# A change to a kernel

A Trainium2 kernel in raw Bass. Each change is traced through the code before it is run; then its result is given, and at the end why.

## The inputs

From the reference program:

~~~python
D_MODEL = 1024
BATCH = 1
SEQ = 256
DEPTH = 2
DEC_BATCH = 1
DEC_SEQ = 64
PAST_LEN = 512
CHUNK = 64
EPS = 1e-6
NEG_INF = -1e30
POOL_WINDOWS = (2, 4, 8, 16)
POOL_GROUPS = 4
POOL_GROUP_DIM = D_MODEL // 8
POOL_WIDTH = POOL_GROUPS * POOL_GROUP_DIM
POOL_HIST = 16 - 1
SWA_HEADS = 8
SWA_KV_HEADS = 2
SWA_HEAD_DIM = 64
SWA_GROUP = SWA_HEADS // SWA_KV_HEADS
SWA_WIDTH = SWA_HEADS * SWA_HEAD_DIM
SWA_KV_WIDTH = SWA_KV_HEADS * SWA_HEAD_DIM
WINDOW = 128
WINDOW_CHUNKS = WINDOW // CHUNK
BAND = WINDOW + CHUNK
NUM_BUCKETS = 32
MAX_DISTANCE = 128
MLA_HEADS = 8
MLA_NOPE_DIM = 64
MLA_ROPE_DIM = 32
MLA_QK_DIM = MLA_NOPE_DIM + MLA_ROPE_DIM
MLA_V_DIM = 64
MLA_Q_LORA = 384
MLA_KV_LORA = 256
MLA_WIDTH = MLA_HEADS * MLA_V_DIM
ROPE_THETA = 10000.0
Q_BLOCK = 128
N_BRANCH = 3
D_FF = -(-8 * D_MODEL // (3 * 256)) * 256
OFF_SWA_Q = POOL_WIDTH
OFF_SWA_K = OFF_SWA_Q + SWA_WIDTH
OFF_SWA_V = OFF_SWA_K + SWA_KV_WIDTH
OFF_MLA_Q = OFF_SWA_V + SWA_KV_WIDTH
~~~

## The kernel

This version passes the check below. Parts that the changes do not touch are left out, as marked.

~~~python
import math
from contextlib import ExitStack
import concourse.bass as bass
import numpy as np
from concourse import mybir
F32 = mybir.dt.float32
F32R = mybir.dt.float32r
ALU = mybir.AluOpType
ACT = mybir.ActivationFunctionType
AX = mybir.AxisListType
ds = bass.ds
DEPTH, D, SEQ, DEC, PAST = 2, 1024, 256, 64, 512
T = SEQ + DEC
KC = D // 128
DFF = 2816
FC = DFF // 128
EPS = 1e-6
CHUNK, WINDOW, BAND = 64, 128, 192
MH, QK, NOPE, ROPE = 8, 96, 64, 32
ROWS = NOPE + 2 * ROPE
NKEY = SEQ + DEC + PAST
KP = NKEY // 2
SK = (DEC + PAST) // 2
KB = -(-NKEY // 128)
POOLS = (2, 4, 8, 16)
HIST = 15
FULLW = HIST + SEQ + HIST + DEC
MSCALE = 1.0 / math.sqrt(QK)
U_KVK, U_KVV, U_KV, U_KR, U_QL, U_POOL, U_SK, U_SV, U_SQ, U_PW, U_QUP, U_GATE, U_MERGE, U_OUT, U_FFN, U_DOWN = (
    0, 1, 2, 4, 5, 8, 12, 13, 14, 18, 19, 22, 46, 58, 66, 110)
NU = 132
RING = 4
LEAD = 3
EARLY = 7
WARM = 4
T_KV, T_KR, T_QL, T_POOL, T_SK, T_SV, T_SQ, T_TV, T_PY, T_Q, T_ATT, T_MERGE, T_FFN = (
    0, 2, 3, 6, 10, 11, 12, 16, 18, 22, 30, 71, 87)
NT = 131
QT = 6
ITEMS, SW_ITEMS = 9, 5
BR_GATES = 12
def gate_unit(g):
    return U_GATE + (g if g < BR_GATES else BR_GATES + 3 * (g - BR_GATES))
def branch_unit(b, r):
    return U_GATE + BR_GATES + 3 * r + 1 + b
def gate_tile(g):
    if g < BR_GATES:
        return T_ATT + g + (0 if g < 2 else (g - 2) // 2)
    return T_ATT + BR_GATES + SW_ITEMS + 6 * (g - BR_GATES)
def branch_tile(b, m):
    return T_ATT + BR_GATES + SW_ITEMS + 6 * (m // 2) + 1 + 2 * b + m % 2
def item_tile(i):
    return T_ATT + (4 + 3 * i if i < SW_ITEMS else BR_GATES + SW_ITEMS + 6 * (i - SW_ITEMS) + 5)
N_KV, N_Q, N_SWK, NNORM = 0, 1, 2, 3
NSTAT = NNORM + 2
C_MIX, C_FFN, C_PS, C_SWQ, C_SWK, C_MQ, C_MKV, C_GQ, C_GK, C_SINK, NPAR = 0, 8, 16, 20, 21, 22, 25, 27, 28, 29, 33
S_COR, S_EPS, S_OWN, NCS = 384, 448, 450, 452
K_ONES, K_BLK, K_ID, K_TAB, K_COR, K_EPS, K_ROW, K_NEG, NCST = 0, 128, 256, 384, 704, 768, 770, 898, 962
TABLE = ((0, 0, 64, 32), (0, 32, 64, 32), (0, 96, 64, 32), (1, 32, 96, 32),
         (1, 0, 112, 16), (1, 16, 96, 16), (1, 64, 112, 16), (1, 80, 96, 16))
CACHED = 4
KEY0 = (320, 448, 576, 704, 0, 128, 192)
VSLOT = (3, 4, 5, 6, 0, 1, 2)
HALF = 64
LATENTS = (((0, 128), (128, 256), (256, PAST)), ((0, 128), (128, PAST)))
CKV0 = (0, 5)
def fresh(kb):
    return slice(0 if kb < KB - 1 else HALF, 128)
def stored(u):
    l, r = divmod(u, NU)
    return l * NU + (r + 6 if r < 2 else r - 2 if r < 8 else r)
VBLK = (0, 64, 128, 256, 320)
PCHUNK = ((1, 256, 0), (0, 192, 640), (0, 0, 768), (1, 0, 1024))
TURNED = (0, 640, 768, 1024, 896, 1152)
SWA = [(0, 64, 0, 0, None), (0, 128, 0, 0, None), (0, 192, 0, 1, 0), (64, 192, 1, 2, 1), (256, 192, 3, 4, 2)]
# ... lines 76 to 97 left out
        self.cache_kr = sem("cache_kr")
# ... lines 99 to 113 left out
        self.kr_turned = sem("kr_turned")
# ... lines 115 to 121 left out
        self.k_square = sem("k_square")
        self.k_ssq = sem("k_ssq")
        self.k_std = sem("k_std")
        self.k_recip = sem("k_recip")
        self.kn_ready = sem("kn_ready")
        self.kn_rope = sem("kn_rope")
        self.v_ready = sem("v_ready")
        self.kt_full = sem("kt_full")
        self.kt_act = sem("kt_act")
        self.kt_dve = sem("kt_dve")
# ... lines 132 to 148 left out
        self.kr_ready = sem("kr_ready")
# ... lines 150 to 166 left out
        self.half_k = sem("half_k")
        self.half_v = sem("half_v")
        self.half_sum = sem("half_sum")
# ... lines 170 to 201 left out
def trunk(nc, w_all, x_in, par_in, cst_in, rb_in, oh_in, lat_in, kr_in, swk_in, swv_in, hist_in,
          y_out, lat_out, kr_out, k_out, v_out, pool_out, scratch):
    base = [(nc.sbuf_base + 63) // 64 * 64]
    def at(name, shape, dt, offset):
        return nc.alloc_sbuf_tensor_at(name, shape, dt, offset=offset)
    def size(shape):
        return int(np.prod(shape[1:])) * 4
    def sb(name, shape, dt=F32):
        t = at(name, shape, dt, base[0])
        base[0] += (size(shape) + 31) // 32 * 32
        return t
    X = sb("X", [128, KC, T])
    AH = sb("AH", [128, KC, T], F32R)
    AL = sb("AL", [128, KC, T], F32R)
    raw = sb("raw", [128, RING, 1024])
    rW = base[0]
    WH = sb("WH", [128, RING, 1024], F32R)
    WF = at("WF", [128, KC, 64], F32, rW + U_KR % RING * 4096)
    WL = sb("WL", [128, RING, 1024], F32R)
    rstd = sb("rstd", [128, T])
    ssum = sb("ssum", [128, T])
    bias = sb("bias", [128, 4, BAND])
# ... lines 224 to 233 left out
    kgain = sb("kgain", [128, 1])
    sink2 = sb("sink2", [128, 4])
    r0 = base[0]
    yPH = sb("yPH", [128, 4, T], F32R)
    yPL = sb("yPL", [128, 4, T], F32R)
    SQ = at("SQ", [128, 4, T], F32, r0)
    sqw = at("sqw", [128, 2, 5, 128], F32, r0)
    krt = at("krt", [128, 3, T], F32, r0 + 4 * T * 4)
# ... lines 242 to 244 left out
    Kt = sb("Kt", [ROWS, MH, NKEY])
    V = sb("V", [128, 7, 512])
    rQ = base[0]
    Q = sb("Q", [ROWS, MH, T])
# ... lines 249 to 253 left out
    Kn = at("Kn", [128, 2, MH, ROWS], F32, rz)
    sqn = at("sqn", [128, 2, 512], F32, rz + 2 * MH * ROWS * 4)
    Vs = sb("Vs", [128, 5, 128])
    kT = sb("kT", [128, 448])
    qsr = at("qsr", [128, 4, T], F32, rQ)
    Ks = at("Ks", [128, 512], F32, rQ)
    Vt = at("Vt", [128, 512], F32, rQ + 512 * 4)
    both = at("both", [128, 2, 128], F32R, rQ + 7 * T * 4)
    kvr = at("kvr", [128, 2, T], F32, rQ)
# ... lines 263 to 266 left out
    BH = at("BH", [128, KC, T], F32R, r1)
    BL = at("BL", [128, KC, T], F32R, r1 + KC * T * 4)
# ... lines 269 to 274 left out
    G = sb("G", [128, 16, T])
# ... lines 276 to 291 left out
    WKH = at("WKH", [128, 2, 1024], F32R, o)
    WKL = at("WKL", [128, 2, 1024], F32R, o + 8192)
# ... lines 294 to 296 left out
    vT = at("vT", [128, 448], F32, o + (4 * FULLW + 6 * T) * 4)
    assert (4 * FULLW + 6 * T + 448) * 4 <= 16384
    o += 16384
    krT = at("krT", [128, NKEY], F32, o)
    brel = at("brel", [8, 256], F32, o)
    o += NKEY * 4
    stdk = at("stdk", [128, 2, T], F32, o + 2 * KP * 4)
    sqm = at("sqm", [128, 4, T], F32, o)
    krn = at("krn", [128, KB, ROPE], F32, o)
    krs = at("krs", [128, KB, ROPE], F32, o + KB * ROPE * 4)
    ssq = at("ssq", [128, KB, MH], F32, o + 2 * KB * ROPE * 4)
    rk = at("rk", [128, KB, MH], F32, o + 2 * KB * ROPE * 4 + KB * MH * 4)
    krm = at("krm", [128, 2, KB], F32, o + 2 * KB * ROPE * 4 + 2 * KB * MH * 4)
# ... lines 310 to 318 left out
    psum = nc.alloc_psum_tensor("psum", [128, 8, 512], F32)
    s = Signals(nc.alloc_semaphore)
    raw_ready = [nc.alloc_semaphore(f"raw_ready{i}") for i in range(RING)]
    DVE_STEPS, POOL_STEPS = 44, 12
    def tbank(t):
        return 4 + t % 4
    def kbank(kb):
        return 4 + 2 * (kb % 2)
    def sbank(idx):
        return (2, 2, 2, 3, 0)[idx]
    def home(u):
        r = u % NU
        return (WKH[:, r, :], WKL[:, r, :]) if r < U_KV else (WH[:, u % RING, :], WL[:, u % RING, :])
    def col(c, l, rows=slice(0, 128), n=1):
        return par[rows, ds(l * NPAR + c, n)]
    onesR, blkR = flat[:, 0:128], flat[:, 128:256]
    ones, blk = onesR.bitcast(F32), blkR.bitcast(F32)
    ident = cst[:, K_ID:K_ID + 128]
# ... lines 337 to 340 left out
    def used(l, u):
# ... lines 342 to 366 left out
        return s.tile_full, l * NT + t + 1
    def qup_pieces(u, src, dst):
        for name in ("rope", "plain"):
            q0 = 2 * (u - U_QUP)
# ... lines 371 to 391 left out
                        t = (h // 2 - 2 if u == U_QUP + 2 else 1) * 3 + c
                        d_ = dst[:, u % RING, t * 128:(t + n) * 128].rearrange("p (c m) -> p c m", c=n)
                        yield d_[:, :, 64 * (h % 2):64 * (h % 2) + 64], s_[:, :, 0:NOPE]
    def even_bank(i):
        return 3 if i < SW_ITEMS - 1 else tbank(item_tile(i) + 1)
    def window_out(i, tp):
        b = tbank(item_tile(i))
        out = psum[:, b, tp * 128:tp * 128 + 128] if SWA[i][4] is None else psum[:, (even_bank(i), b)[tp], 0:128]
        return out.rearrange("p (h q) -> p h q", h=2)
# ... lines 401 to 403 left out
    def _(sp):
# ... lines 405 to 411 left out
        for row, at_row in ((96, 80), (112, 64)):
            sp.dma_start(gains[row:row + 16], gain_pairs[at_row:at_row + 16]).then_inc(s.gains_in, 16)
        sp.dma_start(ckv[:, :, T + 256:NKEY], lat[:, :, 256:PAST]).then_inc(s.cache_lat[2], 16)
        sp.dma_start(X[:, 0:2, :], x_in[:, 0:2, :]).then_inc(s.x_in[0], 16)
        sp.dma_start(raw[:, 2, :], w_all[stored(2)]).then_inc(raw_ready[2], 16)
# ... lines 417 to 465 left out
    def _(pe):
        mm = nc.tensor.matmul
        def products(out, slot, c0, cols, high, low, first, last):
            mm(out, WH[:, slot, c0:c0 + cols], high, start=first, stop=False)
            mm(out, WH[:, slot, c0:c0 + cols], low, start=False, stop=False)
            return mm(out, WL[:, slot, c0:c0 + cols], high, start=False, stop=last)
        def open_tile(l, t):
            if t in (T_KR, T_QL):
                pe.wait_ge(s.v_ready if t % 2 else s.kn_ready, l * KB + CACHED)
            elif T_POOL <= t < T_POOL + 4:
                pe.wait_ge(s.v_ready if t % 2 else s.kn_ready, l * KB + KB - (1 if t < T_POOL + 2 else 0))
            elif t in (T_Q + 5, T_Q + MH, T_Q + MH + 1):
                pe.wait_ge(s.q_plain, 4 * l + {T_Q + 5: 1, T_Q + MH: 3, T_Q + MH + 1: 4}[t])
            elif t >= 4:
                pe.wait_ge(s.tile_free, l * NT + t - 3)
        def dense(l, u, t, between=None):
            open_tile(l, t)
            pe.wait_ge(s.split_ready, l * NU + u + 1)
            out = psum[:, tbank(t), 0:T]
            for k in range(KC):
                if k == KC // 2 and between is not None:
                    between()
                last = products(out, u % RING, k * 128, 128, AH[:, k, :], AL[:, k, :], k == 0, k == KC - 1)
            last.then_inc(s.tile_full, 1)
        def latent_sum(l):
            b = stat_bank(l, N_KV + 1)
            pe.wait_ge(s.kv_sum, l + 1)
            mm(psum[:, b, 0:T], ones, SQ[:, 0, :], start=True, stop=True).then_inc(s.stat_full, 1)
# ... lines 494 to 510 left out
        def stat_bank(l, idx):
            if idx >= 4:
                pe.wait_ge(s.std_ready, l * NSTAT + idx - 3)
            return sbank(idx)
        def split_sum(b, mat):
            mm(psum[:, b, 0:T], mat, sumH[:], start=True, stop=False)
            mm(psum[:, b, 0:T], mat, sumL[:], start=False, stop=True).then_inc(s.stat_full, 1)
        def stat_one(l, n, sem, value, mat):
            b = stat_bank(l, n + 1)
            pe.wait_ge(sem, value)
            split_sum(b, mat)
# ... lines 522 to 534 left out
        def turn_rope(l, part):
            if part == 0:
                pe.wait_ge(s.id_in, 16)
                pe.wait_ge(s.cache_kr, 16 * l + 16)
                pe.wait_ge(s.kr_zero, 2)
            else:
                pe.wait_ge(s.kr_ready, l + 1)
                pe.wait_ge(s.brel_copied, 1)
            for n, kb in enumerate(((0, 1, 2, 3), (4, 5, 6))[part]):
                last = nc.tensor.transpose(psum[:, 3, n * 128:n * 128 + 128], krT[:, KEY0[kb]:KEY0[kb] + 128], ident)
            last.then_inc(s.kr_turned, 1)
        def rope_columns(l):
            open_tile(l, T_KR)
            pe.wait_ge(s.split_ready, l * NU + U_KR + 1)
            for k in range(KC):
                half = slice(k % 2 * 64, k % 2 * 64 + 64)
                last = mm(psum[half, tbank(T_KR), 0:T], WF[:, k, :], X[:, k, :], start=k < 2, stop=k >= KC - 2)
            last.then_inc(s.tile_full, 1)
        def key_rows(l, kb):
# ... lines 554 to 566 left out
            else:
                pe.wait_ge(s.kn_ready, l * KB + kb - 1)
            if kb == 2:
                pe.wait_ge(s.ckv_ready, CKV0[l] + len(LATENTS[l]))
# ... lines 571 to 625 left out
        def turn_keys(l, kb):
            pe.wait_ge(s.kn_rope, l * KB + kb + 1)
            pe.wait_ge(s.kn_ready, l * KB + kb + 1)
            for h in range(MH):
                if kb > 0 and h % 4 == 0:
                    if h == 0:
                        pe.wait_ge(s.kt_act, l * KB + kb)
                    else:
                        pe.wait_ge(s.kt_dve, l * KB + kb)
                last = nc.tensor.transpose(psum[:, h // 4, (h % 4) * 128:(h % 4) * 128 + 128], Kn[:, kb % 2, h, :], ident)
                if h % 4 == 3:
                    last.then_inc(s.kt_full, 1)
        def scores(l, i, part=0):
            if i == 0:
                pe.wait_ge(s.kt_act, l * KB + KB)
                pe.wait_ge(s.kt_dve, l * KB + KB)
                pe.wait_ge(s.qz_ready, 4 * l + 4)
                pe.wait_ge(s.stat_applied, l * NNORM + N_SWK + 1)
                pe.wait_ge(s.cache_k, 16 * l + 16)
            if i == SW_ITEMS and part == 0:
                pe.wait_ge(s.tile_free, l * NT + T_Q + MH)
                pe.wait_ge(s.q_pair, 4 * l + 4)
            if i < 5:
# ... lines 649 to 657 left out
            def sample():
                for j in range(2):
                    for hq in range(2):
                        h = 2 * (i - 5) + hq
                        last = mm(psum[hq * 64:hq * 64 + 64, 2 + j, 0:SK], Q[:, h, SEQ:T],
                                  Kt[:, h, SEQ + j * SK:SEQ + (j + 1) * SK], start=True, stop=True)
                return last
            def prompt():
                for b, (bank, c0, _) in enumerate(PCHUNK):
                    nk = (b + 1) * CHUNK
                    for hq in range(2):
                        h = 2 * (i - 5) + hq
                        last = mm(psum[hq * 64:hq * 64 + 64, bank, c0:c0 + nk], Q[:, h, b * CHUNK:b * CHUNK + CHUNK],
                                  Kt[:, h, 0:nk], start=True, stop=True)
                return last
# ... lines 673 to 755 left out
        def gate(l, g):
            if g == BR_GATES:
                pe.wait_ge(s.tile_free, l * NT + item_tile(SW_ITEMS - 1) + 1)
            dense(l, gate_unit(g), gate_tile(g))
        def branch(l, u, t, yh, yl, k0):
            pe.wait_ge(s.split_ready, l * NU + u + 1)
            for m2 in range(2):
                open_tile(l, t + m2)
                for k in range(4):
                    last = products(psum[:, tbank(t + m2), 0:T], u % RING, (4 * m2 + k) * 128, 128,
                                    yh[:, k0 + k, :], yl[:, k0 + k, :], k == 0, k == 3)
                last.then_inc(s.tile_full, 1)
        def ffn_pair(l, j, q0):
            for q in (q0, q0 + 1):
                t = T_FFN + q
                pe.wait_ge(s.tile_free, l * NT + j * 4 + (t - 3))
                pe.wait_ge(s.split_ready, l * NU + j * 4 + (U_FFN + q + 1))
                slot = (U_FFN + q) % RING
                for k in range(KC):
                    last = products(psum[:, tbank(t), 0:T], slot, k * 128, 128, AH[:, k, :], AL[:, k, :],
                                    k == 0, k == KC - 1)
                last.then_inc(s.tile_full, 1)
# ... lines 778 to 931 left out
    def _(act):
        A = nc.scalar.activation
        def high(l, u):
            act.wait_ge(raw_ready[u % RING], (l * (NU // RING) + u // RING + 1) * 16)
            if u >= RING + U_KV and not NU <= u < NU + U_KV:
                act.wait_ge(*used(l, u - RING))
            if U_QUP <= u < U_QUP + 2:
                act.wait_ge(raw_ready[(u + 1) % RING], (l * (NU // RING) + (u + 1) // RING + 1) * 16)
            if U_QUP <= u < U_QUP + 3:
                for out, src in qup_pieces(u, raw, WH):
                    ins = nc.scalar.copy(out, src)
                ins.then_inc(s.high_ready, 1)
                return
            nc.scalar.copy(home(u)[0], raw[:, u % RING, :]).then_inc(s.high_ready, 2 if u == U_QL else 1)
        def rope_half(l):
            act.wait_ge(s.tile_full, l * NT + T_KR + 1)
            nc.scalar.copy(krt[64:128, 1, :], psum[0:64, tbank(T_KR), 0:T]).then_inc(s.kr_half, 1)
        def cached_first(l):
            lat = lat_in[ds(l, 1)].rearrange("a p c n -> (a p) c n")
            act.dma_start(ckv[:, :, T:T + 128], lat[:, :, 0:128]).then_inc(s.cache_lat[0], 16)
            act.dma_start(krT[64:96, T:NKEY], kr_in[ds(l, 1)].rearrange("a p n -> (a p) n")).then_inc(s.cache_kr, 16)
        def cached_rest(l):
            lat = lat_in[ds(l, 1)].rearrange("a p c n -> (a p) c n")
            act.dma_start(ckv[:, :, T + 128:NKEY], lat[:, :, 128:PAST]).then_inc(s.cache_lat[1], 16)
        def cached_high(l, part):
            keys = slice(*(T + c for c in LATENTS[l][part]))
            act.wait_ge(s.cache_lat[part], 16 * l + 16)
            nc.scalar.copy(ckvH[:, :, keys], ckv[:, :, keys]).then_inc(s.ckv_cache_high, 1)
        def norm_chunk(l, which, k, high=True, square=True):
            if high:
                act.wait_ge(s.x_ready, 16 * l + 8 * which + k + 1)
                A(AH[:, k, :], X[:, k, :], ACT.Copy, scale=col((C_MIX, C_FFN)[which] + k, l)).then_inc(s.h_high, 1)
            if square:
                if k >= 4:
                    act.wait_ge(s.sq_used, 16 * l + 8 * which + k - 3)
                A(SQ[:, k % 4, :], X[:, k, :], ACT.Square).then_inc(s.sq_ready, 1)
        def window_query(l, t):
            act.wait_ge(s.tile_free, l * NT + T_SQ + t + 1)
            A(sqw[:, t // 2, :, t % 2 * 64:t % 2 * 64 + 64], qsr[:, t, :].rearrange("p (c q) -> p c q", c=5), ACT.Square) \
                .then_inc(s.sq_swq, 1)
            A(qw[:, t // 2, :, t % 2 * 64:t % 2 * 64 + 64], qsr[:, t, :].rearrange("p (c q) -> p c q", c=5), ACT.Copy,
              scale=col(C_SWQ, l)).then_inc(s.qz_ready, 1)
        def root(l, n, rows, width, count, e=eps):
            idx = n + 1
            act.wait_ge(s.stat_full, l * NSTAT + idx + 1)
            if n == 0:
                act.wait_ge(s.rstd_ready, 2 * l + 1)
            if n >= 2:
                act.wait_ge(s.stat_applied, l * NNORM + n - 1)
            A(stdk[0:rows, n % 2, 0:width], psum[0:rows, sbank(idx), 0:width], ACT.Sqrt, scale=1.0 / count,
              bias=e[0:rows]).then_inc(s.std_ready, 1)
        def rope_rows(l, part):
            b0, b1 = ((0, CACHED), (CACHED, KB))[part]
            act.wait_ge(s.kr_turned, 2 * l + part + 1)
            src = psum[:, 3, :].rearrange("p (b d) -> p b d", d=128)[:, 0:b1 - b0, 64:96]
            nc.scalar.copy(krn[:, b0:b1, :], src).then_inc(s.kr_rows, 1)
            A(krs[:, b0:b1, :], src, ACT.Square).then_inc(s.kr_square, 1)
        def key_square(l, kb):
            act.wait_ge(s.kn_full, l * KB + kb + 1)
            if kb == KB - 1:
                nc.scalar.copy(Ks[HALF:128, :], psum[0:HALF, kbank(kb), :]).then_inc(s.half_k, 1)
                act.wait_ge(s.half_sum, l + 1)
                act.wait_ge(s.k_ssq, l * KB + kb - 1)
                A(sqn[HALF:128, kb % 2, :], Ks[HALF:128, :], ACT.Square).then_inc(s.k_square, 1)
                return
            if kb >= 2:
                act.wait_ge(s.k_ssq, l * KB + kb - 1)
            A(sqn[:, kb % 2, :], psum[:, kbank(kb), :], ACT.Square).then_inc(s.k_square, 1)
        def value_copy(l, kb):
            rows = fresh(kb)
            act.wait_ge(s.v_full, l * KB + kb + 1)
            if kb == KB - 1:
                nc.scalar.copy(Vt[HALF:128, :], psum[0:HALF, kbank(kb) + 1, :]).then_inc(s.half_v, 1)
                return
            nc.scalar.copy(V[rows, VSLOT[kb], :], psum[rows, kbank(kb) + 1, :]).then_inc(s.v_ready, 1)
        def key_root(l, kb):
            if kb in (0, CACHED):
                act.wait_ge(s.kr_mean, 2 * l + (1 if kb == 0 else 2))
            act.wait_ge(s.k_ssq, l * KB + kb + 1)
            A(rk[:, kb, :], ssq[:, kb, :], ACT.Sqrt, scale=1.0 / QK, bias=krm[:, 1, kb:kb + 1]).then_inc(s.k_std, 1)
        def key_columns(l, kb):
            r0 = fresh(kb).start
            if kb == 0:
                act.wait_ge(s.gains, l + 1)
            act.wait_ge(s.kt_full, 2 * (l * KB + kb) + 1)
            A(Kt[:, 0:4, KEY0[kb] + r0:KEY0[kb] + 128],
              psum[:, 0, :].rearrange("p (h n) -> p h n", h=4)[:, :, r0:128], ACT.Copy,
              scale=kgain[:]).then_inc(s.kt_act, 1)
        def query_pair(l, n):
            if n % 2:
                act.wait_ge(s.tile_free, l * NT + T_Q + n // 2 + 1)
            else:
                act.wait_ge(s.q_turned, 2 * l + n // 2 + 1)
            nc.scalar.copy(Q[NOPE:ROWS, 2 * n + 1, :], Q[NOPE:ROWS, 2 * n, :]).then_inc(s.q_pair, 1)
        def root_stream(l, which):
            idx = 0 if which == 0 else NSTAT - 1
            act.wait_ge(s.stat_full, l * NSTAT + idx + 1)
            A(stdk[:, 0, 0:T], psum[:, sbank(idx), 0:T], ACT.Sqrt, scale=1.0 / D, bias=eps).then_inc(s.std_ready, 1)
        def gate_tanh(l, g):
            act.wait_ge(s.tile_free, l * NT + gate_tile(g) + 1)
            A(G[:, g, :], G[:, g, :], ACT.Tanh, scale=0.5).then_inc(s.gate_ready, 1)
        def softmax_exp(l, i):
            act.wait_ge(s.s_sub, l * ITEMS + i + 1)
# ... lines 1035 to 1047 left out
            A(Pm[:, 64:640].rearrange("p (a n) -> p a n", a=2), psum[:, 2:4, 0:SK], ACT.Exp, scale=rq[:, c + 4:c + 5],
              bias=small[:, 28:29], accum_out=small[:, 12:13]).then_inc(s.p_ready, 1)
        def turned(l, i):
            act.wait_ge(s.pt_full, l * ITEMS + i + 1)
            if i < 2:
                nc.scalar.copy(PTs[:, 256:512], psum[:, 3, 0:256]).then_inc(s.pt_copied_act, 1)
                return
            if i < SW_ITEMS:
                nc.scalar.copy(P2[:], psum[:, 3, 0:256]).then_inc(s.pt_copied_act, 1)
                return
            nc.scalar.copy(PTm[:, 768:1280], psum[:, 2, :]).then_inc(s.pt_copied_act, 1)
        def branch_high(l, i):
            act.wait_ge(s.tile_full, l * NT + item_tile(i) + 1)
            if i < 5:
                for tp in range(2):
                    ins = nc.scalar.copy(yAH[:, 2 * tp:2 * tp + 2, i * 64:i * 64 + 64], window_out(i, tp))
                ins.then_inc(s.ya_high, 1)
                return
            nc.scalar.copy(yAH[:, i - 1, :], psum[:, tbank(item_tile(i)), 0:T]).then_inc(s.ya_high, 1)
        def ffn_high(l, j, f_off):
            act.wait_ge(s.fp_ready, l * FC + j * 2 + (f_off + 1))
            A(actH[:, ds(j * 2 + f_off, 1), :].rearrange("p a n -> p (a n)"), fp[:, f_off % 2, :], ACT.Copy,
              scale=0.5).then_inc(s.act_high, 1)
        def ffn_pair(l, j, p, first=False):
            for q in (2 * p, 2 * p + 1):
# ... lines 1073 to 1075 left out
                else:
                    u = U_FFN + q + LEAD
                    act.wait_ge(raw_ready[u % RING], (l * (NU // RING) + j + (u // RING + 1)) * 16)
                    act.wait_ge(s.tile_full, l * NT + j * 4 + (T_FFN + q))
                    nc.scalar.copy(WH[:, u % RING, :], raw[:, u % RING, :]).then_inc(s.high_ready, 1)
                if q == 2 * p:
                    if not (first and p == 0):
                        ffn_high(l, j, p - 1)
                    act.wait_ge(s.tile_free, l * NT + j * 4 + (T_FFN + 2 * p + 1))
                    A(fth[:, p, :], fa[:, p, :], ACT.Tanh, scale=0.5).then_inc(s.th_ready, 1)
        act.dma_start(ckv[:, :, T:T + 128], lat_in[0:1].rearrange("a p c n -> (a p) c n")[:, :, 0:128]) \
            .then_inc(s.cache_lat[0], 16)
        act.dma_start(krT[64:96, T:NKEY], kr_in[0:1].rearrange("a p n -> (a p) n")).then_inc(s.cache_kr, 16)
        act.wait_ge(s.warm_zero, 1)
        A(small[:, 31:32], ssum[:, 0:1], ACT.Sqrt)
        act.wait_ge(raw_ready[U_KVV], 16)
        for c in range(2):
            half = slice(512 * c, 512 * c + 512)
            nc.scalar.copy(WKH[:, U_KVV, half], raw[:, U_KVV, half]).then_inc(s.first_high, 1)
        act.wait_ge(raw_ready[U_KVK], 16)
        for c in range(2):
            kh, kr = (w.rearrange("k (p c n) -> k c p n", p=4, c=2)[:, c] for w in (WKH[:, U_KVK, :], raw[:, U_KVK, :]))
            nc.scalar.copy(kh, kr).then_inc(s.high_ready if c else s.first_high, 2 if c else 1)
        cached_high(0, 1)
        for l in range(DEPTH):
# ... lines 1101 to 1341 left out
    def _(dve):
        v = nc.vector
        TT, STT = v.tensor_tensor, v.scalar_tensor_tensor
        step = [0]
        def link(l, ins):
            ins.then_inc(s.dve_step, 1)
            step[0] += 1
            dve.wait_ge(s.dve_step, l * DVE_STEPS + step[0])
        def low(l, u):
            wh, wl = home(u)
            dve.wait_ge(s.high_ready, l * NU + u + 1)
            if u == U_QUP:
                for (out, src), (high, _) in zip(qup_pieces(u, raw, WL), qup_pieces(u, raw, WH)):
                    ins = TT(out, src, high.bitcast(F32), ALU.subtract)
                ins.then_inc(s.split_ready, 1)
                return
            TT(wl, raw[:, u % RING, :], wh.bitcast(F32), ALU.subtract).then_inc(s.split_ready, 1)
        def cached_low(l, part):
            keys = slice(*(T + c for c in LATENTS[l][part]))
            if l == part == 0:
                dve.wait_ge(s.first_lat, 1)
            else:
                dve.wait_ge(s.ckv_cache_high, 2 * l + part + l)
            TT(ckvL[:, :, keys], ckv[:, :, keys], ckvH[:, :, keys].bitcast(F32), ALU.subtract).then_inc(s.ckv_ready, 1)
        def full_tile(l, t):
            dve.wait_ge(s.tile_full, l * NT + t + 1)
            return psum[:, tbank(t), :]
        def scaled(l, t, out):
            p = full_tile(l, t)
            TT(out, p[:, 0:T], rstd[:], ALU.mult).then_inc(s.tile_free, 1)
        def norm_low(l, which, k):
            dve.wait_ge(s.h_high, 16 * l + 8 * which + k + 1)
            STT(AL[:, k, :], X[:, k, :], col((C_MIX, C_FFN)[which] + k, l), AH[:, k, :].bitcast(F32),
                ALU.mult, ALU.subtract).then_inc(s.h_ready, 1)
        def stream_rstd(l, which):
            dve.wait_ge(s.std_ready, l * NSTAT + (1 if which == 0 else NSTAT))
            v.reciprocal(rstd[:], stdk[:, 0, 0:T]).then_inc(s.rstd_ready, 1)
            dve.wait_ge(s.rstd_ready, 2 * l + which + 1)
        def recip(l, n, rows, width):
            dve.wait_ge(s.std_ready, l * NSTAT + n + 2)
            r = stdk[0:rows, n % 2, 0:width]
            link(l, v.reciprocal(r, r))
            return r
        def rope_mean(l, part):
            b = (slice(0, CACHED), slice(CACHED, KB))[part]
            dve.wait_ge(s.kr_square, 2 * l + part + 1)
            v.tensor_reduce(krm[:, 0, b], krs[:, b, :], AX.X, ALU.add).then_inc(s.kr_sum, 1)
            dve.wait_ge(s.kr_sum, 2 * l + part + 1)
            v.tensor_scalar(krm[:, 1, b], krm[:, 0, b], 1.0 / QK, EPS, ALU.mult, ALU.add).then_inc(s.kr_mean, 1)
        def key_scale(l, kb):
            if kb == KB - 1:
                dve.wait_ge(s.half_k, l + 1)
                TT(Ks[HALF:128, :], psum[HALF:128, kbank(kb), :], Ks[HALF:128, :], ALU.add).then_inc(s.half_sum, 1)
            dve.wait_ge(s.k_square, l * KB + kb + 1)
            v.tensor_reduce(ssq[:, kb, :], sqn[:, kb % 2, :].rearrange("p (h d) -> p h d", h=MH), AX.X, ALU.add) \
                .then_inc(s.k_ssq, 1)
            if kb == 0:
                rope_mean(l, 0)
            if l == 0 and kb == 2:
                norm_low(l, 0, 0)
                norm_low(l, 0, 1)
            if kb == KB - 1:
                dve.wait_ge(s.half_v, l + 1)
                TT(V[HALF:128, VSLOT[kb], :], psum[HALF:128, kbank(kb) + 1, :], Vt[HALF:128, :], ALU.add) \
                    .then_inc(s.v_ready, 1)
            dve.wait_ge(s.k_std, l * KB + kb + 1)
            v.reciprocal(rk[:, kb, :], rk[:, kb, :]).then_inc(s.k_recip, 1)
            dve.wait_ge(s.k_recip, l * KB + kb + 1)
            rows = fresh(kb)
            src = psum[:, kbank(kb), :] if kb < KB - 1 else Ks[rows, :]
            TT(Kn[rows, kb % 2, :, 0:NOPE], src.rearrange("p (h d) -> p h d", h=MH),
               rk[rows, kb, :, None].to_broadcast([128 - rows.start, MH, NOPE]), ALU.mult).then_inc(s.kn_ready, 1)
        def key_columns(l, kb):
            r0 = fresh(kb).start
            if kb == 0:
                dve.wait_ge(s.gains, l + 1)
            dve.wait_ge(s.kt_full, 2 * (l * KB + kb) + 2)
            v.tensor_scalar(Kt[:, 4:8, KEY0[kb] + r0:KEY0[kb] + 128],
                            psum[:, 1, :].rearrange("p (h n) -> p h n", h=4)[:, :, r0:128],
                            kgain[:], None, ALU.mult).then_inc(s.kt_dve, 1)
        def merged_low(l, m):
            dve.wait_ge(s.m_high, 8 * l + m + 1)
            STT(BL[:, m, :], msum[:, m % 2, :], 0.5, BH[:, m, :].bitcast(F32), ALU.mult, ALU.subtract) \
                .then_inc(s.m_ready, 1)
        def branch_low(l, i):
            t = item_tile(i)
            dve.wait_ge(s.ya_high, l * ITEMS + i + 1)
            if i < 5:
                for tp in range(2):
                    yh, yl = (y[:, 2 * tp:2 * tp + 2, i * 64:i * 64 + 64] for y in (yAH, yAL))
                    ins = TT(yl, window_out(i, tp), yh.bitcast(F32), ALU.subtract)
            else:
                ins = TT(yAL[:, i - 1, :], psum[:, tbank(t), 0:T], yAH[:, i - 1, :].bitcast(F32), ALU.subtract)
            ins.then_inc(s.tile_free, 1)
        def gate_out(l, g):
            p = full_tile(l, gate_tile(g))
            TT(G[:, g, :], p[:, 0:T], rstd[:], ALU.mult).then_inc(s.tile_free, 1)
        def softmax_start(l, i):
            dve.wait_ge(s.s_full, l * ITEMS + i + 1)
            if i < 5:
                nk = SWA[i][1]
                sink = sink2[:]
                P = Ps[:, :, 0:nk]
# ... lines 1445 to 1460 left out
        def softmax_end(l, i):
            dve.wait_ge(s.p_ready, l * ITEMS + i + 1)
            if i < 5:
                nk = SWA[i][1]
                P = Ps[:, :, 0:nk]
# ... lines 1466 to 1475 left out
        def turned(l, i):
            dve.wait_ge(s.pt_full, l * ITEMS + i + 1)
            if i < 2:
                ins = v.tensor_copy(PTs[:, 0:256], psum[:, 2, 0:256])
            elif i < 5:
                ins = v.tensor_copy(PTs[:], psum[:, 2, :])
            else:
                ins = v.tensor_copy(PTm[:, 0:768].rearrange("p (a n) -> p a n", a=2), psum[:, 0:2, 0:384])
            ins.then_inc(s.pt_copied, 1)
        def branch_out(l, b, m):
            p = full_tile(l, branch_tile(b, m))
            dve.wait_ge(s.gate_ready, 24 * l + 8 * b + m + 1)
            G_ = G[:, 8 * b + m, :]
            STT(G_, G_, 1.0, p[:, 0:T], ALU.add, ALU.mult).then_inc(s.tile_free, 1)
# ... lines 1490 to 1503 left out
        def ffn_product(l, j, f_off):
            p = f_off % 2
            dve.wait_ge(s.ab_ready, l * FC + j * 2 + (f_off + 1))
            dve.wait_ge(s.th_ready, l * FC + j * 2 + (f_off + 1))
            STT(fp[:, p, :], fth[:, p, :], 1.0, fab[:, p, :], ALU.add, ALU.mult).then_inc(s.fp_ready, 1)
        def ffn_low(l, j, f_off):
            dve.wait_ge(s.fp_ready, l * FC + j * 2 + (f_off + 1))
            dve.wait_ge(s.act_high, l * FC + j * 2 + (f_off + 1))
            STT(actL[:, ds(j * 2 + f_off, 1), :].rearrange("p a n -> p (a n)"), fp[:, f_off % 2, :], 0.5,
                actH[:, ds(j * 2 + f_off, 1), :].rearrange("p a n -> p (a n)").bitcast(F32),
                ALU.mult, ALU.subtract).then_inc(s.act_ready, 1)
# ... lines 1515 to 1552 left out
        for l in range(DEPTH):
# ... lines 1554 to 1582 left out
            TT(WF[:], raw[:, U_KR % RING, :].rearrange("p (k c) -> p k c", k=KC)[:, :, 0:64],
               col(C_MIX, l, n=KC)[:, :, None].to_broadcast([128, KC, 64]), ALU.mult).then_inc(s.split_ready, 1)
            low(l, U_QL)
            low(l, U_QL + 1)
# ... lines 1587 to 1592 left out
            dve.wait_ge(s.kr_half, l + 1)
            TT(krt[64:128, 0, :], p[64:128, 0:T], krt[64:128, 1, :], ALU.add).then_inc(s.tile_free, 1)
            dve.wait_ge(s.tile_free, l * NT + T_KR + 1)
            link(l, TT(krt[64:128, 0, :], krt[64:128, 0, :], rstd[64:128], ALU.mult))
            TT(krt[64:96, 1, :], krt[64:96, 0, :], cos[64:96], ALU.mult)
            link(l, TT(krt[64:96, 2, :], krt[96:128, 0, :], sin[96:128], ALU.mult))
            TT(krT[64:96, 0:T], krt[64:96, 1, :], krt[64:96, 2, :], ALU.add).then_inc(s.kr_ready, 1)
            scaled(l, T_QL, qlr[:, 0, :])
            dve.wait_ge(s.std_ready, l * NSTAT + N_KV + 2)
            for n, keys in enumerate((slice(0, 128), slice(128, T))):
# ... lines 1603 to 1775 left out
    def _(pool):
        g_ = nc.gpsimd
        step, highs = [0], [0]
        def link(l, ins):
            ins.then_inc(s.pool_step, 1)
            step[0] += 1
            pool.wait_ge(s.pool_step, l * POOL_STEPS + step[0])
        def sum_squares(l, which, k0=1, k1=KC):
            c = 16 * l + 8 * which
            for k in range(k0, k1):
                pool.wait_ge(s.sq_ready, c + k + 1)
                if k == 1:
                    g_.tensor_tensor(ssum[:], SQ[:, 0, :], SQ[:, 1, :], ALU.add).then_inc(s.sq_used, 2)
                else:
                    pool.wait_ge(s.sq_used, c + k)
                    g_.tensor_tensor(ssum[:], ssum[:], SQ[:, k % 4, :], ALU.add).then_inc(s.sq_used, 1)
        def low(l, u):
            pool.wait_ge(s.high_ready, l * NU + u + 1)
            if U_QUP <= u < U_QUP + 3:
                for (out, src), (high, _) in zip(qup_pieces(u, raw, WL), qup_pieces(u, raw, WH)):
                    ins = g_.tensor_tensor(out, src, high.bitcast(F32), ALU.subtract)
                ins.then_inc(s.split_ready, 1)
                return
            g_.tensor_tensor(WL[:, u % RING, :], raw[:, u % RING, :], WH[:, u % RING, :].bitcast(F32), ALU.subtract) \
                .then_inc(s.split_ready, 1)
        def ab(l, j, p):
            pool.wait_ge(s.tile_free, l * NT + j * 4 + (T_FFN + 2 * p + 2))
            g_.tensor_tensor(fab[:, p, :], fa[:, p, :], fb[:, p, :], ALU.mult).then_inc(s.ab_ready, 1)
        def split(a):
            g_.tensor_copy(sumH[:], a).then_inc(s.sum_high, 1)
            highs[0] += 1
            pool.wait_ge(s.sum_high, highs[0])
            return g_.tensor_tensor(sumL[:], a, sumH[:].bitcast(F32), ALU.subtract)
        def split_mix(l, which):
            pool.wait_ge(s.sq_used, 16 * l + 8 * which + 8)
            pool.wait_ge(s.stat_full, l * NSTAT + (NSTAT - 1 if which else 0))
            split(ssum[:]).then_inc(s.mix_split, 1)
        def sum_query_squares(l):
            pool.wait_ge(s.sq_q, l + 1)
            link(l, g_.tensor_tensor(SQ[:, 0, :], SQ[:, 0, :], SQ[:, 1, :], ALU.add))
            link(l, g_.tensor_tensor(SQ[:, 0, :], SQ[:, 0, :], SQ[:, 2, :], ALU.add))
        def split_query_sum(l):
            pool.wait_ge(s.stat_full, l * NSTAT + N_KV + 2)
            split(SQ[:, 0, :]).then_inc(s.q_sum, 1)
        def rope_keys(l, kb):
            if kb in (0, CACHED):
                pool.wait_ge(s.kr_rows, 2 * l + (1 if kb == 0 else 2))
            if kb >= 2:
                pool.wait_ge(s.kt_full, 2 * (l * KB + kb) - 2)
            pool.wait_ge(s.k_recip, l * KB + kb + 1)
            groups = Kn[:, kb % 2, :, :].rearrange("p (i e) (g d) -> p i (e g) d", e=2, d=ROPE // 2)
            scale = rk[:, kb, :].rearrange("p (i e) -> p i e", e=2)
            for a, at_heads in enumerate((slice(4, 16, 11), slice(6, 14, 7))):
                ins = g_.tensor_tensor(groups[:, :, at_heads, :],
                                       krn[:, kb:kb + 1, None, a * 16:a * 16 + 16].to_broadcast([128, MH // 2, 2, 16]),
                                       scale[:, :, :, None].to_broadcast([128, MH // 2, 2, 16]), ALU.mult)
            ins.then_inc(s.kn_rope, 1)
        g_.memset(krT[0:64, :], 0.0).then_inc(s.kr_zero, 1)
        pool.wait_ge(s.kr_zero, 1)
        g_.memset(krT[96:128, :], 0.0).then_inc(s.kr_zero, 1)
        pool.wait_ge(s.kr_zero, 2)
        for l in range(DEPTH):
            step[0] = 0
            if l > 0:
                pool.wait_ge(s.down_full, 8 * l)
            g_.memset(Kn[:, :, :, NOPE:ROWS], 0.0).then_inc(s.kn_zero, 1)
            pool.wait_ge(s.kn_zero, l + 1)
            for kb in range(CACHED):
# ... lines 1844 to 1859 left out
            pool.wait_ge(s.sq_kv, l + 1)
            g_.tensor_tensor(SQ[:, 0, :], SQ[:, 0, :], SQ[:, 1, :], ALU.add).then_inc(s.kv_sum, 1)
            for kb in range(CACHED, KB):
                rope_keys(l, kb)
# ... lines 1864 to 1919 left out
def kernel(x_prompt, x_sample, cache_mla_latent, cache_mla_krope, cache_swa_k, cache_swa_v,
# ... lines 1921 to 1926 left out
    def tiles(w):
        k, m = w.shape
        return w.reshape(k // 128, 128, m // 128, 128).transpose(2, 0, 1, 3)
    def units(ts):
        n = -(-len(ts) // 8)
        out = np.zeros((8 * n, 128, 128), np.float32)
        out[:len(ts)] = ts
        return out.reshape(n, 8, 128, 128).transpose(0, 2, 1, 3).reshape(n, 128, 1024)
    def by_m(w):
        return units(tiles(w).reshape(-1, 128, 128))
# ... lines 1937 to 1942 left out
        part = [wi[:, off[i]:off[i + 1]] for i in range(8)]
# ... lines 1944 to 1968 left out
    def cols(g):
        return a32(g).reshape(-1, 128).T
    par = np.zeros((128, DEPTH, NPAR), np.float32)
    for l in range(DEPTH):
# ... lines 1973 to 1975 left out
        par[:, l, C_SWQ] = np.tile(a32(swa_q_norm[l]), 2)
        par[:, l, C_SWK] = np.tile(a32(swa_k_norm[l]), 2)
# ... lines 1978 to 2024 left out
    args = [nc.dram_tensor(k, a.shape, F32, kind="ExternalInput").ap() for k, a in arrays.items()]
    args += [nc.dram_tensor(k, shape, F32, kind="ExternalOutput").ap() for k, shape in outs.items()]
    args.append(nc.dram_tensor("scratch", (8, 64 * 257), F32, kind="Internal").ap())
# ... lines 2028 to 2031 left out
    kr = res["kr_out"].transpose(0, 2, 1)[:, None]
# ... lines 2033 to 2039 left out
~~~

## The check

Each version is built for the chip and then run in the instruction-level simulator with its race detector on. The run must end, and the outputs must be finite and agree with the reference within bounds. A version can fail by a data race, a semaphore race, a deadlock, NaN or inf, wrong values, a read of memory that it has not written, or a refusal by the build. The simulator fills memory that was never written with NaN and refuses most reads of bytes that still belong to an earlier tile.

## Change 1, to the kernel above

~~~diff
--- before.py
+++ after.py
@@ -66,6 +66,8 @@
 CKV0 = (0, 5)
 def fresh(kb):
     return slice(0 if kb < KB - 1 else HALF, 128)
+def slots(kb):
+    return MH if kb < KB - 1 else MH // 2
 def stored(u):
     l, r = divmod(u, NU)
     return l * NU + (r + 6 if r < 2 else r - 2 if r < 8 else r)
@@ -256,7 +258,7 @@
     Vs = sb("Vs", [128, 5, 128])
     kT = sb("kT", [128, 448])
     qsr = at("qsr", [128, 4, T], F32, rQ)
-    Ks = at("Ks", [128, 512], F32, rQ)
+    Ks = at("Ks", [128, 256], F32, rQ)
     Vt = at("Vt", [128, 512], F32, rQ + 512 * 4)
     both = at("both", [128, 2, 128], F32R, rQ + 7 * T * 4)
     kvr = at("kvr", [128, 2, T], F32, rQ)
@@ -297,7 +299,8 @@
     vT = at("vT", [128, 448], F32, o + (4 * FULLW + 6 * T) * 4)
     assert (4 * FULLW + 6 * T + 448) * 4 <= 16384
     o += 16384
-    krT = at("krT", [128, NKEY], F32, o)
+    krT = at("krT", [128, T + HALF], F32, o)
+    krC = at("krC", [128, 128], F32, o + (T + HALF) * 4)
     brel = at("brel", [8, 256], F32, o)
     o += NKEY * 4
     stdk = at("stdk", [128, 2, T], F32, o + 2 * KP * 4)
@@ -535,13 +538,16 @@
         def turn_rope(l, part):
             if part == 0:
                 pe.wait_ge(s.id_in, 16)
-                pe.wait_ge(s.cache_kr, 16 * l + 16)
+                pe.wait_ge(s.cache_kr, 64 * l + 64)
                 pe.wait_ge(s.kr_zero, 2)
             else:
                 pe.wait_ge(s.kr_ready, l + 1)
                 pe.wait_ge(s.brel_copied, 1)
-            for n, kb in enumerate(((0, 1, 2, 3), (4, 5, 6))[part]):
-                last = nc.tensor.transpose(psum[:, 3, n * 128:n * 128 + 128], krT[:, KEY0[kb]:KEY0[kb] + 128], ident)
+            if part == 0:
+                nc.tensor.transpose(psum[:, 3, 0:128], krC[:], ident).then_inc(s.kr_turned, 1)
+                return
+            for n in range(3):
+                last = nc.tensor.transpose(psum[:, 3, n * 128:n * 128 + 128], krT[:, n * 128:n * 128 + 128], ident)
             last.then_inc(s.kr_turned, 1)
         def rope_columns(l):
             open_tile(l, T_KR)
@@ -626,6 +632,12 @@
         def turn_keys(l, kb):
             pe.wait_ge(s.kn_rope, l * KB + kb + 1)
             pe.wait_ge(s.kn_ready, l * KB + kb + 1)
+            if kb == KB - 1:
+                pe.wait_ge(s.kt_act, l * KB + kb)
+                for h in range(4):
+                    last = nc.tensor.transpose(psum[:, 0, h * 128:h * 128 + 128], Kn[:, kb % 2, h, :], ident)
+                last.then_inc(s.kt_full, 2)
+                return
             for h in range(MH):
                 if kb > 0 and h % 4 == 0:
                     if h == 0:
@@ -946,10 +958,14 @@
         def rope_half(l):
             act.wait_ge(s.tile_full, l * NT + T_KR + 1)
             nc.scalar.copy(krt[64:128, 1, :], psum[0:64, tbank(T_KR), 0:T]).then_inc(s.kr_half, 1)
+        def rope_cached(l):
+            kr = kr_in[ds(l, 1)].rearrange("a p n -> (a p) n")
+            for j in range(CACHED):
+                act.dma_start(krC[ROPE * j:ROPE * j + ROPE, :], kr[:, 128 * j:128 * j + 128]).then_inc(s.cache_kr, 16)
         def cached_first(l):
             lat = lat_in[ds(l, 1)].rearrange("a p c n -> (a p) c n")
             act.dma_start(ckv[:, :, T:T + 128], lat[:, :, 0:128]).then_inc(s.cache_lat[0], 16)
-            act.dma_start(krT[64:96, T:NKEY], kr_in[ds(l, 1)].rearrange("a p n -> (a p) n")).then_inc(s.cache_kr, 16)
+            rope_cached(l)
         def cached_rest(l):
             lat = lat_in[ds(l, 1)].rearrange("a p c n -> (a p) c n")
             act.dma_start(ckv[:, :, T + 128:NKEY], lat[:, :, 128:PAST]).then_inc(s.cache_lat[1], 16)
@@ -983,16 +999,20 @@
         def rope_rows(l, part):
             b0, b1 = ((0, CACHED), (CACHED, KB))[part]
             act.wait_ge(s.kr_turned, 2 * l + part + 1)
-            src = psum[:, 3, :].rearrange("p (b d) -> p b d", d=128)[:, 0:b1 - b0, 64:96]
+            if part == 0:
+                src = psum[:, 3, 0:128].rearrange("p (b d) -> p b d", d=ROPE)
+            else:
+                src = psum[:, 3, :].rearrange("p (b d) -> p b d", d=128)[:, 0:b1 - b0, 64:96]
             nc.scalar.copy(krn[:, b0:b1, :], src).then_inc(s.kr_rows, 1)
             A(krs[:, b0:b1, :], src, ACT.Square).then_inc(s.kr_square, 1)
         def key_square(l, kb):
             act.wait_ge(s.kn_full, l * KB + kb + 1)
             if kb == KB - 1:
-                nc.scalar.copy(Ks[HALF:128, :], psum[0:HALF, kbank(kb), :]).then_inc(s.half_k, 1)
-                act.wait_ge(s.half_sum, l + 1)
+                nc.scalar.copy(Ks[0:HALF, :], psum[HALF:128, kbank(kb), 0:256]).then_inc(s.half_k, 1)
+                nc.scalar.copy(Ks[HALF:128, :], psum[0:HALF, kbank(kb), 256:512]).then_inc(s.half_k, 1)
+                act.wait_ge(s.half_sum, 2 * l + 2)
                 act.wait_ge(s.k_ssq, l * KB + kb - 1)
-                A(sqn[HALF:128, kb % 2, :], Ks[HALF:128, :], ACT.Square).then_inc(s.k_square, 1)
+                A(sqn[:, kb % 2, 0:256], Ks[:], ACT.Square).then_inc(s.k_square, 1)
                 return
             if kb >= 2:
                 act.wait_ge(s.k_ssq, l * KB + kb - 1)
@@ -1008,15 +1028,16 @@
             if kb in (0, CACHED):
                 act.wait_ge(s.kr_mean, 2 * l + (1 if kb == 0 else 2))
             act.wait_ge(s.k_ssq, l * KB + kb + 1)
-            A(rk[:, kb, :], ssq[:, kb, :], ACT.Sqrt, scale=1.0 / QK, bias=krm[:, 1, kb:kb + 1]).then_inc(s.k_std, 1)
+            n = slots(kb)
+            A(rk[:, kb, 0:n], ssq[:, kb, 0:n], ACT.Sqrt, scale=1.0 / QK, bias=krm[:, 1, kb:kb + 1]).then_inc(s.k_std, 1)
         def key_columns(l, kb):
-            r0 = fresh(kb).start
             if kb == 0:
                 act.wait_ge(s.gains, l + 1)
             act.wait_ge(s.kt_full, 2 * (l * KB + kb) + 1)
-            A(Kt[:, 0:4, KEY0[kb] + r0:KEY0[kb] + 128],
-              psum[:, 0, :].rearrange("p (h n) -> p h n", h=4)[:, :, r0:128], ACT.Copy,
-              scale=kgain[:]).then_inc(s.kt_act, 1)
+            out, src = Kt[:, 0:4, KEY0[kb]:KEY0[kb] + 128], psum[:, 0, :].rearrange("p (h n) -> p h n", h=4)
+            if kb == KB - 1:
+                out, src = Kt[:, 0:4, T - HALF:T], src[:, :, 0:HALF]
+            A(out, src, ACT.Copy, scale=kgain[:]).then_inc(s.kt_act, 1)
         def query_pair(l, n):
             if n % 2:
                 act.wait_ge(s.tile_free, l * NT + T_Q + n // 2 + 1)
@@ -1085,7 +1106,7 @@
                     A(fth[:, p, :], fa[:, p, :], ACT.Tanh, scale=0.5).then_inc(s.th_ready, 1)
         act.dma_start(ckv[:, :, T:T + 128], lat_in[0:1].rearrange("a p c n -> (a p) c n")[:, :, 0:128]) \
             .then_inc(s.cache_lat[0], 16)
-        act.dma_start(krT[64:96, T:NKEY], kr_in[0:1].rearrange("a p n -> (a p) n")).then_inc(s.cache_kr, 16)
+        rope_cached(0)
         act.wait_ge(s.warm_zero, 1)
         A(small[:, 31:32], ssum[:, 0:1], ACT.Sqrt)
         act.wait_ge(raw_ready[U_KVV], 16)
@@ -1390,10 +1411,13 @@
             v.tensor_scalar(krm[:, 1, b], krm[:, 0, b], 1.0 / QK, EPS, ALU.mult, ALU.add).then_inc(s.kr_mean, 1)
         def key_scale(l, kb):
             if kb == KB - 1:
-                dve.wait_ge(s.half_k, l + 1)
-                TT(Ks[HALF:128, :], psum[HALF:128, kbank(kb), :], Ks[HALF:128, :], ALU.add).then_inc(s.half_sum, 1)
+                for e in range(2):
+                    rows, cols = slice(HALF * e, HALF * e + HALF), slice(256 * e, 256 * e + 256)
+                    dve.wait_ge(s.half_k, 2 * l + e + 1)
+                    TT(Ks[rows, :], psum[rows, kbank(kb), cols], Ks[rows, :], ALU.add).then_inc(s.half_sum, 1)
             dve.wait_ge(s.k_square, l * KB + kb + 1)
-            v.tensor_reduce(ssq[:, kb, :], sqn[:, kb % 2, :].rearrange("p (h d) -> p h d", h=MH), AX.X, ALU.add) \
+            n = slots(kb)
+            v.tensor_reduce(ssq[:, kb, 0:n], sqn[:, kb % 2, 0:n * NOPE].rearrange("p (h d) -> p h d", h=n), AX.X, ALU.add) \
                 .then_inc(s.k_ssq, 1)
             if kb == 0:
                 rope_mean(l, 0)
@@ -1405,20 +1429,20 @@
                 TT(V[HALF:128, VSLOT[kb], :], psum[HALF:128, kbank(kb) + 1, :], Vt[HALF:128, :], ALU.add) \
                     .then_inc(s.v_ready, 1)
             dve.wait_ge(s.k_std, l * KB + kb + 1)
-            v.reciprocal(rk[:, kb, :], rk[:, kb, :]).then_inc(s.k_recip, 1)
+            v.reciprocal(rk[:, kb, 0:n], rk[:, kb, 0:n]).then_inc(s.k_recip, 1)
             dve.wait_ge(s.k_recip, l * KB + kb + 1)
-            rows = fresh(kb)
-            src = psum[:, kbank(kb), :] if kb < KB - 1 else Ks[rows, :]
-            TT(Kn[rows, kb % 2, :, 0:NOPE], src.rearrange("p (h d) -> p h d", h=MH),
-               rk[rows, kb, :, None].to_broadcast([128 - rows.start, MH, NOPE]), ALU.mult).then_inc(s.kn_ready, 1)
+            src = psum[:, kbank(kb), :] if kb < KB - 1 else Ks[:]
+            TT(Kn[:, kb % 2, 0:n, 0:NOPE], src.rearrange("p (h d) -> p h d", h=n),
+               rk[:, kb, 0:n, None].to_broadcast([128, n, NOPE]), ALU.mult).then_inc(s.kn_ready, 1)
         def key_columns(l, kb):
-            r0 = fresh(kb).start
             if kb == 0:
                 dve.wait_ge(s.gains, l + 1)
             dve.wait_ge(s.kt_full, 2 * (l * KB + kb) + 2)
-            v.tensor_scalar(Kt[:, 4:8, KEY0[kb] + r0:KEY0[kb] + 128],
-                            psum[:, 1, :].rearrange("p (h n) -> p h n", h=4)[:, :, r0:128],
-                            kgain[:], None, ALU.mult).then_inc(s.kt_dve, 1)
+            out, src = Kt[:, 4:8, KEY0[kb]:KEY0[kb] + 128], psum[:, 1, :].rearrange("p (h n) -> p h n", h=4)
+            if kb == KB - 1:
+                out = Kt[:, 4:8, T - HALF:T]
+                src = psum[:, 0, :].rearrange("p (h n) -> p h n", h=4)[:, :, HALF:128]
+            v.tensor_scalar(out, src, kgain[:], None, ALU.mult).then_inc(s.kt_dve, 1)
         def merged_low(l, m):
             dve.wait_ge(s.m_high, 8 * l + m + 1)
             STT(BL[:, m, :], msum[:, m % 2, :], 0.5, BH[:, m, :].bitcast(F32), ALU.mult, ALU.subtract) \
@@ -1596,7 +1620,8 @@
             link(l, TT(krt[64:128, 0, :], krt[64:128, 0, :], rstd[64:128], ALU.mult))
             TT(krt[64:96, 1, :], krt[64:96, 0, :], cos[64:96], ALU.mult)
             link(l, TT(krt[64:96, 2, :], krt[96:128, 0, :], sin[96:128], ALU.mult))
-            TT(krT[64:96, 0:T], krt[64:96, 1, :], krt[64:96, 2, :], ALU.add).then_inc(s.kr_ready, 1)
+            TT(krT[64:96, 0:T], krt[64:96, 1, :], krt[64:96, 2, :], ALU.add)
+            TT(krT[64:96, T:T + HALF], krt[64:96, 1, T - HALF:T], krt[64:96, 2, T - HALF:T], ALU.add).then_inc(s.kr_ready, 1)
             scaled(l, T_QL, qlr[:, 0, :])
             dve.wait_ge(s.std_ready, l * NSTAT + N_KV + 2)
             for n, keys in enumerate((slice(0, 128), slice(128, T))):
@@ -1813,8 +1838,8 @@
         def sum_query_squares(l):
             pool.wait_ge(s.sq_q, l + 1)
             link(l, g_.tensor_tensor(SQ[:, 0, :], SQ[:, 0, :], SQ[:, 1, :], ALU.add))
+        def split_query_sum(l):
             link(l, g_.tensor_tensor(SQ[:, 0, :], SQ[:, 0, :], SQ[:, 2, :], ALU.add))
-        def split_query_sum(l):
             pool.wait_ge(s.stat_full, l * NSTAT + N_KV + 2)
             split(SQ[:, 0, :]).then_inc(s.q_sum, 1)
         def rope_keys(l, kb):
@@ -1823,12 +1848,13 @@
             if kb >= 2:
                 pool.wait_ge(s.kt_full, 2 * (l * KB + kb) - 2)
             pool.wait_ge(s.k_recip, l * KB + kb + 1)
-            groups = Kn[:, kb % 2, :, :].rearrange("p (i e) (g d) -> p i (e g) d", e=2, d=ROPE // 2)
-            scale = rk[:, kb, :].rearrange("p (i e) -> p i e", e=2)
+            n = slots(kb)
+            groups = Kn[:, kb % 2, 0:n, :].rearrange("p (i e) (g d) -> p i (e g) d", e=2, d=ROPE // 2)
+            scale = rk[:, kb, 0:n].rearrange("p (i e) -> p i e", e=2)
             for a, at_heads in enumerate((slice(4, 16, 11), slice(6, 14, 7))):
                 ins = g_.tensor_tensor(groups[:, :, at_heads, :],
-                                       krn[:, kb:kb + 1, None, a * 16:a * 16 + 16].to_broadcast([128, MH // 2, 2, 16]),
-                                       scale[:, :, :, None].to_broadcast([128, MH // 2, 2, 16]), ALU.mult)
+                                       krn[:, kb:kb + 1, None, a * 16:a * 16 + 16].to_broadcast([128, n // 2, 2, 16]),
+                                       scale[:, :, :, None].to_broadcast([128, n // 2, 2, 16]), ALU.mult)
             ins.then_inc(s.kn_rope, 1)
         g_.memset(krT[0:64, :], 0.0).then_inc(s.kr_zero, 1)
         pool.wait_ge(s.kr_zero, 1)
~~~

### Trace

1. The hunks in order.
- `slots(kb)` is new: 8, or 4 for kb 6.
- `Ks` shrinks to 256 columns.
- `krT` shrinks to 384 columns, and `krC` (128 columns) is placed at byte 1536 of the same region.
- `turn_rope` waits for `cache_kr` 64l+64. Part 0 transposes `krC` once; part 1 transposes `krT` at n*128.
- `turn_keys` at kb 6 makes four transposes into bank 0 and adds 2 to `kt_full`.
- `rope_cached` issues four DMAs into `krC`.
- `rope_rows` part 0 reads 32-column blocks.
- ACT `key_square` at kb 6 makes two copies, each adding 1 to `half_k`. It waits `half_sum` 2l+2 and squares 256 columns.
- `key_root` uses slots, and ACT `key_columns` at kb 6 reads bank 0, columns 0:64 of each block.
- DVE `key_scale` makes two adds and uses slots.
- DVE `key_columns` at kb 6 reads bank 0, columns 64:128 of each block.
- A second `krT` add fills columns 320:384.
- Pool moves the second query-square add into `split_query_sum`.
- `rope_keys` uses slots.

2. Does `krC` fit? `krT` takes 384*4 = 1536 bytes and `krC` 512, so they end at 2048 of 3328. `brel` is [8,256], bytes 0 to 1023, so it meets only `krT`, and part 1 still waits `brel_copied`. The two memsets of `krT` stop at byte 1536 and do not touch `krC`.

3. Is every byte of `krC` written before the transpose? j = 0..3 fills partitions 0:32, 32:64, 64:96 and 96:128, each with 128 keys. Each DMA adds 16, so a layer adds 64. Layer 0 waits for 64 and layer 1 for 128, which are full totals. The Trainium skill on DMA says only the full count means that the data landed, and both waits ask for it. The layer 1 DMA call sits in lines left out. Its order after layer 0's transpose is not printed, though ACT itself waits `kr_turned` in `rope_rows`.

4. Are the part 0 rows right? The transpose puts key p on partition p and chunk j, dimension d at column 32j+d. The `(b d)` view with d=32 gives [128,4,32] for `krn[:, 0:4, :]`. `KEY0` 320, 448, 576, 704 are cached keys 0, 128, 256, 384, so the order matches.

5. Part 1 reads columns 0:128, 128:256 and 256:384. The third block is tokens 256..319, then columns 320:384. `krT[64:96, T:T+HALF]` receives tokens 256..319 again, before `kr_ready`. Thus `krn[:, 6]` holds the same 64 tokens in both halves. Partitions 0:64 and 96:128 were zeroed over all 384 columns. Both adds are on DVE, inputs share a start quadrant, and the increment is on the later one in a FIFO queue. No unwritten byte is read.

6. Do the K halves agree? The old code summed `psum[0:64]` and `psum[64:128]` over all 512 columns. The new one sums columns 0:256 onto partitions 0:64 (heads 0..3) and 256:512 onto 64:128 (heads 4..7). Slot h of the upper half is head h+4 and keeps parity, which `slice(4, 16, 11)` and `slice(6, 14, 7)` need. After transposition, columns 0:64 of each block are heads 0..3 and 64:128 are heads 4..7. The destinations `Kt[:, 0:4, 256:320]` and `Kt[:, 4:8, 256:320]` match. Values are right.

7. Counts. `kt_full` gains 2 at kb 6, as before. `half_k` in layer 0 goes 1, 2, and in layer 1 goes 3, 4; the waits 2l+e+1 are 1, 2, 3, 4. `half_sum` reaches 2 and 4, as waited. `k_ssq`, `k_std`, `k_recip`, `kn_ready` and `kn_rope` still gain one per block. PE leaves out `kt_dve` at kb 6, but writes only bank 0, whose last reader at kb 5 is ACT, covered by `kt_act`. The later `scores` waits for both at KB.

8. Who else touches the banks during the split copy? At kb 6 `kbank` is 4. ACT's first copy reads `psum[64:128, 4, 0:256]` and adds 1. Its second reads `psum[0:64, 4, 256:512]`. DVE's e=0 add waits only for `half_k` 2l+1, then reads `psum[0:64, 4, 0:256]`. Is the second ACT copy ordered with that add? It has no wait, and the add does not wait for 2l+2. Both may read bank 4, quadrants 0 and 1, at once. The old code waited for its only copy of that bank before adding. The Trainium skill on PSUM says that two engines on one bank and 32-partition quadrant collide, ScalarE read with VectorE read included, even at disjoint columns. Nothing printed separates these two.

9. The same question for `key_columns` at kb 6. One instruction adds 2, so ACT's wait 2(l*KB+6)+1 and DVE's 2(l*KB+6)+2 open together. ACT reads `psum[:, 0]`, columns 0:64 of each block; DVE reads `psum[:, 0]`, columns 64:128. All four quadrants of bank 0 are shared, with no edge between `kt_act` and `kt_dve`. Before, DVE read bank 1. That is a second unordered pair, after the first in program order.

10. `Ks` in partitions 0:64 is a new access at `rQ`. `kvr` and `qsr` span all 128 partitions there, and their lifetimes met the old `Ks` on 64:128. ACT's square waits `half_sum`, and DVE's read of `Ks` follows `k_square`. `Kn`, slots 0..3, is written on all rows by DVE and Pool before `turn_keys`. No fault shows.

11. The moved Pool add keeps two `link` steps per layer if each helper is called once. It lengthens the life of `SQ[:, 2, :]`, which `sqw[:, 1]` overlaps. The calls are in lines left out, so nothing is decided there. `window_query` t=0 writes `sqw[:, 0]` over `SQ[:, 0]`, which had to stay intact up to the split before too, and t=2 follows t=0 on ACT.

12. Weighing. Layout, counts and values hold. What remains is the pair in step 8, then the one in step 9: two engines reading one bank and quadrant without order. No line closes either. They are reads only, so values alone would not expose them in a byte-wise model, and whether the detector counts read against read is the doubt. By the chip's rule the forecast is a PSUM bank conflict, first at `half_k` of layer 0.

Verdict before the run: it fails with a data race (chance of passing: 42 in 100).

### Result

The version failed with a data race.

~~~text
PsumBankConflict: PSUM bank conflict (core 0): DVE READ(psum) and the earlier Activation READ(psum) both use PSUM bank 4, partitions 0-31, and nothing orders them: the earlier instruction is Activation instruction #76 and engine DVE is only synchronized with Activation instructions through #75.
Prior Instruction I-6670 : ACT TensorCopy out=[dt.float32@Ks_88_set+16384:[[256, 64], [1, 256]]] in=[dt.float32@psum_set+2304:[[4096, 64], [1, 256]]]  update:S[half_k]++1
Current Instruction I-8274 : DVE TensorTensor wait:S[half_k]>=1 out=[dt.float32@Ks_88_set:[[256, 64], [1, 256]]] in=[dt.float32@psum_set+2048:[[4096, 64], [1, 256]], dt.float32@Ks_88_set:[[256, 64], [1, 256]]] op=AluOpType.add  update:S[half_sum]++1
~~~

## Trying a fix

Step 8 found it: DVE's e=0 add, `half_k`>=1, reads `psum_set+2048` while ACT's second copy, instruction #76, reads `psum_set+2304`; both are bank 4, partitions 0-31, and DVE is synchronized through #75. Waiting for 2l+2 orders both copies. Step 9's bank 0 pair needs one bank per engine.

~~~diff
--- before.py
+++ after.py
@@ -634,8 +634,9 @@
             pe.wait_ge(s.kn_ready, l * KB + kb + 1)
             if kb == KB - 1:
-                pe.wait_ge(s.kt_act, l * KB + kb)
-                for h in range(4):
-                    last = nc.tensor.transpose(psum[:, 0, h * 128:h * 128 + 128], Kn[:, kb % 2, h, :], ident)
-                last.then_inc(s.kt_full, 2)
+                for b, freed in enumerate((s.kt_act, s.kt_dve)):
+                    pe.wait_ge(freed, l * KB + kb)
+                    for h in range(2):
+                        last = nc.tensor.transpose(psum[:, b, h * 128:h * 128 + 128], Kn[:, kb % 2, 2 * b + h, :], ident)
+                    last.then_inc(s.kt_full, 1)
                 return
             for h in range(MH):
@@ -1037,5 +1038,6 @@
             out, src = Kt[:, 0:4, KEY0[kb]:KEY0[kb] + 128], psum[:, 0, :].rearrange("p (h n) -> p h n", h=4)
             if kb == KB - 1:
-                out, src = Kt[:, 0:4, T - HALF:T], src[:, :, 0:HALF]
+                out = Kt[:, :, T - HALF:T].rearrange("p (e h) n -> p e h n", e=2)[:, :, 0:2, :]
+                src = psum[:, 0, 0:256].rearrange("p (h e n) -> p e h n", h=2, e=2)
             A(out, src, ACT.Copy, scale=kgain[:]).then_inc(s.kt_act, 1)
         def query_pair(l, n):
@@ -1414,5 +1416,5 @@
                 for e in range(2):
                     rows, cols = slice(HALF * e, HALF * e + HALF), slice(256 * e, 256 * e + 256)
-                    dve.wait_ge(s.half_k, 2 * l + e + 1)
+                    dve.wait_ge(s.half_k, 2 * l + 2)
                     TT(Ks[rows, :], psum[rows, kbank(kb), cols], Ks[rows, :], ALU.add).then_inc(s.half_sum, 1)
             dve.wait_ge(s.k_square, l * KB + kb + 1)
@@ -1441,6 +1443,6 @@
             out, src = Kt[:, 4:8, KEY0[kb]:KEY0[kb] + 128], psum[:, 1, :].rearrange("p (h n) -> p h n", h=4)
             if kb == KB - 1:
-                out = Kt[:, 4:8, T - HALF:T]
-                src = psum[:, 0, :].rearrange("p (h n) -> p h n", h=4)[:, :, HALF:128]
+                out = Kt[:, :, T - HALF:T].rearrange("p (e h) n -> p e h n", e=2)[:, :, 2:4, :]
+                src = psum[:, 1, 0:256].rearrange("p (h e n) -> p e h n", h=2, e=2)
             v.tensor_scalar(out, src, kgain[:], None, ALU.mult).then_inc(s.kt_dve, 1)
         def merged_low(l, m):
~~~

Both ACT copies now precede both DVE adds. The four transposes remain: slots 0 and 1 go to bank 0 for ACT, slots 2 and 3 to bank 1 for DVE, so heads 0, 1, 4, 5 and 2, 3, 6, 7 reach their columns. `kt_full` still gains 2 per block, and no wait between ACT and DVE is added there. Risks are the views with three free dimensions and a hidden fault around the moved Pool add, whose callers are left out. A pass is likely. Chance of passing: 79 in 100.

The patched version passed the check.

The run confirms the two repairs together; neither was tried alone, and the patched version was not run on a chip. It is a cure: both copies now end before either add, and each engine reads its own bank. Step 9's pair did not need a bank per engine: a wait between the two reads of bank 0 would have ordered them as well. It gives up the overlap of ACT's second copy with DVE's first add, and PE again waits for `kt_dve` at kb 6. The four transposes and the 256-column sums stay.

## Why change 1 failed

What decides is the bank and the quadrant, not the bytes. The Trainium skill's PSUM page reports that a ScalarE read against a VectorE read on one bank and quadrant, at disjoint columns too, was measured as a `PSUM_COLLISION` in which the colliding readers mostly get wrong data. The kernel before the change made one copy of bank 4 and waited for it with `l + 1`, and its `key_columns` kept ACT on bank 0 and DVE on bank 1.

On a chip. The two reads could therefore collide if they overlap in time; this version was not run on one.

The trace in hindsight. Step 8 decided it, and it holds. The result settles the doubt in step 12: the checker does count a read against a read. Step 9's pair was not reached by the failing run; the patched version lacks it, since ACT reads bank 0 and DVE bank 1, `kt_full` rises by 1 per bank, and the `kt_dve` wait returns. Step 11, the layer 1 part of step 3 and the `rQ` lifetimes in step 10 rested on left-out lines. The pass shows no fault of the checker's kind there.

To carry over. When one PSUM copy is split into several and its semaphore counts each, check that each access by another engine to a bank and quadrant that a copy touches is ordered with that copy, before or after it, reads at disjoint columns included.
